# A change to a kernel

A Trainium2 kernel in raw Bass. Each change is traced through the code before it is run; then its result is given, and at the end why.

## The inputs

From the reference program:

~~~python
D_MODEL = 1024
BATCH = 1
SEQ = 256
DEPTH = 2
HEAD_DIM = 64
HGRN_WIDTH = D_MODEL // 4
HGRN_HEADS = HGRN_WIDTH // HEAD_DIM
HGRN_KEY_DIM = HEAD_DIM
HGRN_VAL_DIM = HEAD_DIM
HGRN_KEY_WIDTH = HGRN_HEADS * HGRN_KEY_DIM
HGRN_CHUNK = 64
ATTN_WIDTH = 3 * D_MODEL // 8
ATTN_HEADS = ATTN_WIDTH // HEAD_DIM
DILATED_PAIRS = ((128, 1), (512, 4), (2048, 16))
ATTN_BLOCK = 128
NUM_BUCKETS = 32
MAX_DISTANCE = 2048
SSM_WIDTH = D_MODEL - HGRN_WIDTH - ATTN_WIDTH
SSM_HEADS = SSM_WIDTH // HEAD_DIM
SSM_GROUPS = 2
SSM_STATE = 128
SSM_CONV = 4
SSM_CHUNK = 64
SSM_CONV_CH = SSM_WIDTH + 2 * SSM_GROUPS * SSM_STATE
MIX_WIDTH = HGRN_WIDTH + ATTN_WIDTH + SSM_WIDTH
IN_SIZES = (HGRN_KEY_WIDTH, HGRN_KEY_WIDTH, HGRN_WIDTH, HGRN_WIDTH, ATTN_WIDTH, ATTN_WIDTH, ATTN_WIDTH, SSM_WIDTH, SSM_CONV_CH, SSM_HEADS)
IN_COLS = 2 * HGRN_KEY_WIDTH + 2 * HGRN_WIDTH + 3 * ATTN_WIDTH + SSM_WIDTH + SSM_CONV_CH + SSM_HEADS
PEER_HEADS = 8
PEER_NKEYS = 128
PEER_DKEY = 128
def setup_inputs(seed=0):
    out = dict(first_inputs(seed))
    for name, value in second_inputs(seed + 1).items():
        if name != "x":
            out[name + "_2"] = value
    return out
def setup_inputs(seed=0):
    import zlib
    import numpy as np
    out = dict(_drawn_inputs(seed))
    spreads = {}
    factors = {'hgrn_norm_w': 6.446,
     'q_norm_w': 8.0,
     'k_norm_w': 8.0,
     'rel_bias': 3.554,
     'ssm_d': 5.503,
     'ssm_norm_w': 3.073,
     'ffn_norm_w': 8.0,
     'peer_w_query': 2.682,
     'peer_sub_keys': 2.692,
     'peer_down': 2.978,
     'peer_up': 2.681,
     'norm_mix_2': 4.598,
     'norm_ffn_2': 2.954,
     'norm_final_2': 8.21,
     'rg_conv_b_2': 3.059,
     'rg_b_a_2': 29.031,
     'rg_b_x_2': 22.028,
     'nsa_b_gate_2': 64.0,
     'nsa_pe_k_2': 64.0,
     'nsa_pe_v_2': 64.0}
    for name, (base, spread) in spreads.items():
        noise = np.random.default_rng([zlib.crc32(name.encode()), seed]).standard_normal(out[name].shape)
        drawn = base * np.exp(spread * noise) if base else spread * noise
        out[name] = jnp.asarray(drawn.astype(out[name].dtype))
    for name, factor in factors.items():
        out[name] = (out[name] * factor).astype(out[name].dtype)
    return out
~~~

## The kernel

This version passes the check below. Parts that the changes do not touch are left out, as marked.

~~~python
from contextlib import ExitStack
import numpy as np
import concourse.bass as bass
from concourse import mybir
F32 = mybir.dt.float32
U32 = mybir.dt.uint32
U8 = mybir.dt.uint8
ALU = mybir.AluOpType
ACT = mybir.ActivationFunctionType
AX = mybir.AxisListType
P = 128
T = 256
TT = T // P
D = 1024
KD = D // P
DEPTH = 2
HD = 64
SLOT = KD * 512
SLOTS = 3
EPS = 1e-6
U_I, U_G, U_Q, U_K, U_V, U_Z = 0, 256, 512, 896, 1280, 1664
AH = 6
SH = 6
SG = 2
PH = 8
TOPK = 16
NKEYS = 128
HYBRID_BLOCKS = 11
NSA_BLOCKS = 9
RG_BLOCKS_N = 7
STEPS_PEER = 128
STEPS_MLP = 32
RING = 4
NEG = -1.0e30
NUM_BUCKETS = 32
MAX_DISTANCE = 2048
NH = 16
NG = 4
NC = 15
ROWS = 64 * 3 + 384 + 6
COLS = 8 + 8 + 28 + 7
class Chain:
    def __init__(self, eng, sem):
        self.eng, self.sem, self.n = eng, sem, 0
    def add(self, ins):
        self.n += 1
        ins.then_inc(self.sem, 1)
    def sync(self):
        self.eng.wait_ge(self.sem, self.n)
    def link(self, ins):
        self.add(ins)
        self.sync()
def program(nc, I, out):
    ctx = ExitStack()
    with ctx:
        def sb(n, s, d=F32):
            return ctx.enter_context(nc.sbuf_tensor(n, s, d))
        ring = sb("weight_ring", [P, SLOTS * SLOT])
        X = sb("residual", [P, TT, D])
        HT = sb("hidden_T", [P, KD, T])
        arena = sb("arena", [P, 32768])
        ident = sb("identity", [P, P])
# ... lines 63 to 65 left out
        iota = sb("iota_row", [P, P])
        pcol = sb("column_params", [P, COLS])
        prow = sb("row_params", [P, ROWS])
        pdt = sb("dt_params", [SH, 4])
        lball = sb("lower_bounds", [P, DEPTH, 2])
        lb = sb("lower_bound_now", [P, 2, 2])
        subk = sb("sub_keys_T", [P, NKEYS])
        stat = sb("statistics", [P, 256])
        zrow = sb("zeros", [P, 512])
        bank = [ctx.enter_context(nc.psum_tensor(f"bank{i}", [P, 512], F32)) for i in range(8)]
        class Places:
            def __init__(self, at=0):
                self.at = at
            def __call__(self, *dims):
# ... lines 80 to 88 left out
        at = Places()
        QC, FC = at(512), at(512)
        U = at(TT, 2048)
        XC = at(7, T)
        DT = at(T)
        MIX = at(TT, D)
        MIXERS_AT = at.at
        GE, LC, BC, KEY = at(512), at(512), at(512), at(512)
        reset = at(512)
        EX = at(8, 512)
        QL, KL = at(2, 512), at(2, 512)
        AD = at(TT, 4, P)
        AX01 = at(4, P)
        OH, OS, GS = at(TT, 4, HD), at(TT, 4, HD), at(TT, 4, HD)
        at2 = Places(MIXERS_AT)
        TOEP = at2(AH, T)
        QK, SQ = at2(TT, 12, HD), at2(TT, 12, HD)
        QKT = at2(6, T)
        PR = at2(AH, 384)
        PT = at2(AH, 3, P)
        at3 = Places(MIXERS_AT)
        XV, XA = at3(7, T), at3(7, T)
        XS, XD = at3(TT, SH, HD), at3(TT, SH, HD)
        DEC = at3(SH, 384)
        SC = at3(SH, 384)
        GT = at3(SG, 384)
        ones, dtv, cum, tmp1, tmp2, tmp3, tmp4 = (at3(T) for _ in range(7))
        sel = at3(SH, P)
        YS, YQ, ZS = at3(TT, 384), at3(TT, 384), at3(TT, 384)
        at4 = Places()
        XN = at4(TT, D)
        JUNK = at4(TT, D)
        QT = at4(PH, T)
        S1 = at4(TT, 16, NKEYS)
        S2 = at4(TT, 16, NKEYS)
        V16, I16, I16F = at4(TT, 16, 16), at4(TT, 16, 16), at4(TT, 16, 16)
        CAND, CAND2 = at4(TT, PH, 256), at4(TT, PH, 256)
        TS, POS, PA, PB = at4(TT, PH, 16), at4(TT, PH, 16), at4(TT, PH, 16), at4(TT, PH, 16)
        N1, N2 = at4(TT, PH, 16), at4(TT, PH, 16)
        PAF, PBF = at4(TT, PH, 16), at4(TT, PH, 16)
        EQ = at4(TT, PH, 16, 16)
        at5 = Places(2 * TT * D)
        YG, XB, XR, RG_R, RG_I, RG_T, RG_V, RG_A = (at5(KD, T) for _ in range(8))
        rcol = at5(80)
# ... lines 133 to 135 left out
        ZC = at6(4, T)
        KS = at6(2, NG, T)
        VS = at6(2, TT, 256)
        GATE = at6(TT, 48)
        GV = at6(NH, 6)
        SB = at6(2, 800)
        PTN = at6(2, 1024)
        OA = at6(TT, D)
# ... lines 144 to 147 left out
        HID = at6(2, 2, 30)
        CBIAS = at6(4)
        KC = at6(60)
        VC = at6(4, HD)
        ncol = at6(16)
        nrow = at6(48 + D)
        WT = arena[:, :].rearrange("p (n t) -> p n t", t=T)
        scratch = ring[:, 2 * SLOT:3 * SLOT]
        IT = scratch[:, 0:768].rearrange("p (w t) -> p w t", t=T)
        OH1 = scratch[:, 768:768 + 1024].rearrange("p (s n) -> p s n", n=P)
        OH2 = scratch[:, 1792:1792 + 1024].rearrange("p (s n) -> p s n", n=P)
        act_g = scratch[:, 768:1280].rearrange("p (s n) -> p s n", n=T)
        act_c = scratch[:, 1280:2304].rearrange("p (s n) -> p s n", n=T)
        SST = stat[:, 0:24]
        names = (
            "block_loaded0 block_loaded1 block_loaded2 params_loaded sel_loaded gate_bank_free "
            "norm_squares norm_mean norm_root norm_scaled norm_turned norm_hidden "
            "proj_done proj_out_act proj_out_dve "
            "gate_exp forget_ready log_forget level_exponent level_decay level_qk level_scores level_kept "
# ... lines 167 to 170 left out
            "xs_turned xs_ready cum_rows decay_exponent decay_ready decayed_scores ssm_product z_silu ssm_mean ssm_root "
            "mix_turned mix_T out_added "
            "key_scores scores_copied gate_bent gate_exp_ready choice_ready choice_turned choice_T "
            "onehots_ready gates_product zeros_ready "
            "step_loaded0 step_loaded1 step_loaded2 step_loaded3 step_used hidden_ready hidden_act hidden_gated "
            "stream_added stage_done act_chain dve_chain pe_chain "
            "rg_gates rg_gate_act rg_half rg_tanh rg_root_in rg_root rg_state "
# ... lines 178 to 180 left out
        S = {n: ctx.enter_context(nc.semaphore(n)) for n in names}
        const_loaded = ctx.enter_context(nc.semaphore("const_loaded"))
        bias_product = ctx.enter_context(nc.semaphore("bias_product"))
        masks_ready = ctx.enter_context(nc.semaphore("masks_ready"))
        bounds_exp = ctx.enter_context(nc.semaphore("bounds_exp"))
        bounds_done = ctx.enter_context(nc.semaphore("bounds_done"))
        bias_ready = ctx.enter_context(nc.semaphore("bias_ready"))
        bias_stored = ctx.enter_context(nc.semaphore("bias_stored"))
        section_done = ctx.enter_context(nc.semaphore("section_done"))
        section_open = ctx.enter_context(nc.semaphore("section_open"))
        section_passed = ctx.enter_context(nc.semaphore("section_passed"))
        out_stored = ctx.enter_context(nc.semaphore("out_stored"))
        toep_dram = nc.dram_tensor("distance_bias_scratch", (AH, 384), F32, kind="Internal").ap()
        block = ctx.enter_context(nc.Block())
        def section_end(eng, n):
            eng.drain().then_inc(section_done, 1)
            eng.wait_ge(section_open, n + 1)
            eng.sem_inc(section_passed, 1)
        class Stages:
            def __init__(self, eng):
                self.eng, self.n = eng, 0
            def end(self):
                self.n += 1
                self.eng.drain().then_inc(S["stage_done"], 1)
                self.eng.wait_ge(S["stage_done"], 3 * self.n)
                self.eng.drain()
        @block.sync
        def _(sp):
            def dense(blocks, load):
                for b in range(blocks):
                    if b >= SLOTS:
                        sp.wait_ge(S["proj_done"], 2 * (b - SLOTS + 1))
                    s = b % SLOTS
                    sp.dma_start(ring[:, s * SLOT:(s + 1) * SLOT], load(b)).then_inc(S[f"block_loaded{s}"], 16)
            def stream(blocks, steps, load):
                sp.wait_ge(S["proj_done"], 2 * blocks)
                for r in range(RING):
                    sp.dma_start(ring[:, r * 2048:(r + 1) * 2048], load(r)).then_inc(S[f"step_loaded{r}"], 16)
                with sp.Fori(1, steps // RING) as it:
                    for r in range(RING):
                        sp.wait_ge(S["step_used"], it * RING + (r - RING + 1))
                        sp.dma_start(ring[:, r * 2048:(r + 1) * 2048], load(it * RING + r)).then_inc(
                            S[f"step_loaded{r}"], 16)
            def section_clear(n):
                sp.wait_ge(section_done, n * 3 + 3)
                sp.sem_inc(section_passed, 1)
                for name in names:
                    sp.sem_clear(S[name])
                sp.drain().then_inc(section_open, 1)
            for dst, name in ((ident, "c_ident"), (arena[:, 30300:31324].rearrange("p (l t) -> p l t", t=P), "c_masks"), (causal, "c_causal"), (anti, "c_anti"),
                              (iota, "c_iota"), (lball, "lower_bounds_in")):
                sp.dma_start(dst[:], I[name]).then_inc(const_loaded, 16)
            sp.dma_start(X[:], I["x"].rearrange("b (t p) d -> p (b t) d", p=P)).then_inc(const_loaded, 16)
            sp.dma_start(arena[0:NUM_BUCKETS + 1, 31600:31600 + AH], I["rel_bias_aug"]).then_inc(const_loaded, 16)
            sp.dma_start(arena[0:NUM_BUCKETS + 1, 31700:31700 + 384], I["c_bucket"]).then_inc(const_loaded, 16)
            sp.wait_ge(bias_ready, 1)
            sp.dma_start(toep_dram, arena[0:AH, 32200:32200 + 384]).then_inc(bias_stored, 16)
            sp.wait_ge(bias_stored, 16)
            with sp.Fori(0, DEPTH) as l:
                dense(HYBRID_BLOCKS, lambda b: I["dense_h"][l, b])
                stream(HYBRID_BLOCKS, STEPS_PEER, lambda i: I["experts"][l, i])
                section_clear(l)
            dense(RG_BLOCKS_N, lambda b: I["dense_rg"][b])
            stream(RG_BLOCKS_N, STEPS_MLP, lambda i: I["mlp"][0, i])
            section_clear(DEPTH)
            dense(NSA_BLOCKS, lambda b: I["dense_nsa"][b])
            stream(NSA_BLOCKS, STEPS_MLP, lambda i: I["mlp"][1, i])
            sp.wait_ge(S["final_out"], TT)
            sp.dma_start(out["y"].rearrange("b (t p) d -> p (b t) d", p=P), XN).then_inc(out_stored, 16)
            sp.wait_ge(out_stored, 16)
        @block.tensor
        def _(pe):
            mm = nc.tensor.matmul
            stages = Stages(pe)
            def turn(o, i, n=P):
                return nc.tensor.transpose(o, i, ident[0:n, 0:n])
            def norm(count):
                for tt in range(TT):
                    pe.wait_ge(S["norm_scaled"], count * TT + tt + 1)
                    for kq in range(2):
                        for k in range(4):
                            last = turn(bank[tt * 2 + kq][:, k * P:(k + 1) * P],
                                        XN[:, tt, (kq * 4 + k) * P:(kq * 4 + k + 1) * P])
                        last.then_inc(S["norm_turned"], 1)
# ... lines 265 to 329 left out
            def hybrid():
# ... lines 331 to 439 left out
                                      start=True, stop=True)
                            if h % 4 == 3:
                                last.then_inc(S["key_scores"], 1)
                pe.wait_ge(S["choice_ready"], 3)
                for w, src in enumerate((N1, N2, TS)):
                    for tt in range(TT):
                        last = turn(bank[w][:, tt * P:(tt + 1) * P], src[:, tt, :, :].rearrange("p a b -> p (a b)"))
                    last.then_inc(S["choice_turned"], 1)
                stages.end()
                with pe.Fori(0, T // 8) as it:
                    for half in range(2):
                        pe.wait_ge(S["onehots_ready"], it * 2 + (half + 1))
                        for j in range(4):
                            last = mm(bank[half][:, j * P:(j + 1) * P], OH1[:, half * 4 + j, :], OH2[:, half * 4 + j, :],
                                      start=True, stop=True)
                        last.then_inc(S["gates_product"], 1)
                stages.end()
                stream(STEPS_PEER)
            with pe.Fori(0, DEPTH) as l:
                hybrid()
                section_end(pe, l)
            stages.n = 0
# ... lines 462 to 478 left out
            pe.sem_inc(S["proj_done"], 2)
# ... lines 480 to 525 left out
            pe.sem_inc(S["proj_done"], 2)
# ... lines 527 to 586 left out
            norm(1)
            pe.wait_ge(S["norm_hidden"], 8)
            stream(STEPS_MLP)
        @block.scalar
        def _(act):
            A = nc.scalar.activation
            stages = Stages(act)
            chain = Chain(act, S["act_chain"])
            def norm(count):
                for tt in range(TT):
                    A(JUNK[:, tt, :], X[:, tt, :], ACT.Square, accum_out=SST[:, tt:tt + 1]).then_inc(S["norm_squares"], 1)
                act.wait_ge(S["norm_mean"], count + 1)
                A(SST[:, 4:6], SST[:, 2:4], ACT.Sqrt).then_inc(S["norm_root"], 1)
# ... lines 600 to 610 left out
            def hybrid(l):
# ... lines 612 to 666 left out
                for n in range(8):
                    act.wait_ge(S["key_scores"], n + 1)
                    h0, c = n // 2 % 2 * 4, n % 2
                    A(S1[:, n // 4, :, :].rearrange("p (h c) n -> p h c n", c=2)[:, h0:h0 + 4, c, :],
                      bank[n][:].rearrange("p (h n) -> p h n", h=4), ACT.Copy).then_inc(S["scores_copied"], 1)
                act.wait_ge(S["gate_bent"], 1)
                A(CAND[:, :, :, 0:16], TS[:], ACT.Exp).then_inc(S["gate_exp_ready"], 1)
                for w in range(3):
                    act.wait_ge(S["choice_turned"], w + 1)
                    A(IT[:, w, :], bank[w][:, 0:T], ACT.Copy).then_inc(S["choice_T"], 1)
                stages.end()
                act.sem_inc(S["gate_bank_free"], 2)
                with act.Fori(0, T // 8) as it:
                    for half in range(2):
                        act.wait_ge(S["gates_product"], it * 2 + (half + 1))
                        A(WT[:, :, bass.ds(it * 8 + half * 4, 4)], bank[half][:].rearrange("p (t n) -> p n t", t=4),
                          ACT.Copy).then_inc(S["gate_bank_free"], 1)
                stages.end()
                stream_act(STEPS_PEER, ACT.Gelu_apprx_tanh)
            def stream_act(steps, func):
                with act.Fori(0, steps // RING) as it:
                    for r in range(RING):
                        act.wait_ge(S["hidden_ready"], it * RING + (r + 1))
                        A(act_g[:, r % 2, :], bank[r % 2][:, 0:T], func).then_inc(S["hidden_act"], 1)
            with act.Fori(0, DEPTH) as l:
                hybrid(l)
                section_end(act, l)
            stages.n = 0
            act.dma_start(rcol, I["cols_rg"]).then_inc(S["params_loaded"], 16)
            norm(0)
            for b in range(2):
# ... lines 698 to 775 left out
        def _(dve):
            V = nc.vector
# ... lines 778 to 780 left out
            def bc(ap, shape):
                return ap.broadcast_to(shape)
            def norm(count, weights):
                dve.wait_ge(S["norm_squares"], 2 * count + 2)
                V.tensor_scalar(SST[:, 2:4], SST[:, 0:2], 1.0 / D, EPS, ALU.mult, ALU.add).then_inc(S["norm_mean"], 1)
                dve.wait_ge(S["norm_root"], count + 1)
                link(V.reciprocal(SST[:, 6:8], SST[:, 4:6]))
                for tt in range(TT):
                    V.tensor_scalar(XN[:, tt, :], X[:, tt, :], SST[:, 6 + tt:7 + tt], None, ALU.mult).then_inc(
                        S["norm_scaled"], 1)
                turned_out(S["norm_turned"], S["norm_hidden"], 4 * count, weights)
# ... lines 792 to 824 left out
            dve.wait_ge(bounds_done, 3)
            V.reciprocal(lo, lo).then_inc(bounds_done, 1)
            dve.wait_ge(bounds_done, 4)
            V.tensor_tensor(lball[:, 1, :], lball[:, 1, :], lo, ALU.mult).then_inc(bounds_done, 1)
            V.memset(lball[:, 0, :], 0.0).then_inc(bounds_done, 1)
            dve.wait_ge(bounds_done, 6)
            dve.wait_ge(masks_ready, 1)
            dve.wait_ge(bias_product, 1)
            V.tensor_copy(arena[0:AH, 32200:32200 + 384], bank[0][0:AH, 0:384]).then_inc(bias_ready, 1)
            dve.wait_ge(bias_ready, 1)
            def hybrid(l):
                V.memset(zrow[:], 0.0).then_inc(S["zeros_ready"], 1)
                dve.wait_ge(S["params_loaded"], 64)
                link(V.tensor_copy(lb[:, 0, :], lball[:, bass.ds(l, 1), :].rearrange("p a b -> p (a b)")))
                link(V.tensor_scalar(lb[:, 1, :], lb[:, 0, :], -1.0, 1.0, ALU.mult, ALU.add))
                norm(0, pcol[:, 0:8])
                out_half(0, FC)
# ... lines 842 to 1038 left out
                    add(V.max(V16[:, a, b, 0:8], S1[:, a, b, :]))
                sync()
                for a, b in rowsn:
                    add(V.match_replace(S2[:, a, b, :], V16[:, a, b, 0:8], S1[:, a, b, :], -3.0e38))
                    add(V.max_index(i16[:, a, b, 0:8], V16[:, a, b, 0:8], S1[:, a, b, :]))
                sync()
                for a, b in rowsn:
                    add(V.max(V16[:, a, b, 8:16], S2[:, a, b, :]))
                sync()
                for a, b in rowsn:
                    add(V.max_index(i16[:, a, b, 8:16], V16[:, a, b, 8:16], S2[:, a, b, :]))
                sync()
                add(V.tensor_copy(I16F[:], i16))
                for tt in range(TT):
# ... lines 1053 to 1060 left out
                    add(V.max(TS[:, a, b, 0:8], CAND[:, a, b, :]))
                sync()
                for a, b in rowsc:
                    add(V.match_replace(CAND2[:, a, b, :], TS[:, a, b, 0:8], CAND[:, a, b, :], -3.0e38))
                    add(V.max_index(pos[:, a, b, 0:8], TS[:, a, b, 0:8], CAND[:, a, b, :]))
                sync()
                for a, b in rowsc:
                    add(V.max(TS[:, a, b, 8:16], CAND2[:, a, b, :]))
                sync()
                for a, b in rowsc:
                    add(V.max_index(pos[:, a, b, 8:16], TS[:, a, b, 8:16], CAND2[:, a, b, :]))
                sync()
                N1f, N2f = N1[:].rearrange("p a b c -> p (a b) c"), N2[:].rearrange("p a b c -> p (a b) c")
                tsf = TS[:].rearrange("p a b c -> p (a b) c")
# ... lines 1075 to 1089 left out
                    V.tensor_reduce(n, eq, AX.X, ALU.add).then_inc(S["choice_ready"], 1)
# ... lines 1091 to 1094 left out
                link(V.reciprocal(stat[:, 32:48], SST[:, 0:16]))
                V.tensor_tensor(TS[:], ge, bc(stat[:, 32:48].rearrange("p (a b) -> p a b", a=2).unsqueeze(3), [P, 2, PH, 16]),
                                ALU.mult).then_inc(S["choice_ready"], 1)
                stages.end()
                with dve.Fori(0, T // 8) as it:
                    for half in range(2):
                        dve.wait_ge(S["gate_bank_free"], it * 2 + (half + 1))
                        for j in range(4):
                            t = it * 8 + (half * 4 + j)
                            V.tensor_scalar(OH1[:, half * 4 + j, :], iota[:], IT[:, 0, bass.ds(t, 1)], None, ALU.is_equal)
                            last = V.tensor_scalar(OH2[:, half * 4 + j, :], iota[:], IT[:, 1, bass.ds(t, 1)], IT[:, 2, bass.ds(t, 1)],
                                                   ALU.is_equal, ALU.mult)
                        last.then_inc(S["onehots_ready"], 1)
                stages.end()
                stream_dve(STEPS_PEER, True)
            def add_rows(first):
                n = 0
                for b in (first, first + 1):
                    for tt in range(TT):
                        dve.wait_ge(S["proj_done"], 2 * b + 1 + tt)
                        c0 = (b - first) * 512
                        n += 1
                        V.tensor_tensor(X[:, tt, c0:c0 + 512], X[:, tt, c0:c0 + 512], bank[4 + 2 * (b % 2) + tt][:],
                                        ALU.add).then_inc(S["out_added"], 1)
                    dve.wait_ge(S["out_added"], n)
                    dve.sem_inc(S["proj_out_dve"], 1)
# ... lines 1121 to 1129 left out
                    tt, c0 = o // 2, (o % 2) * 512
                    V.tensor_tensor(X[:, tt, c0:c0 + 512], X[:, tt, c0:c0 + 512], bank[4 + o][:], ALU.add).then_inc(
                        S["stream_added"], 1)
            with dve.Fori(0, DEPTH) as l:
                hybrid(l)
                section_end(dve, l)
            stages.n = 0
# ... lines 1137 to 1277 left out
def constants():
# ... lines 1279 to 1281 left out
    c["c_iota"] = np.tile(np.arange(P, dtype=np.float32), (P, 1))
# ... lines 1283 to 1308 left out
def blocks_of(w, n=512):
    rows, cols = w.shape
    pad = -cols % n
    if pad:
        w = np.concatenate([w, np.zeros((rows, pad), w.dtype)], 1)
    v = w.reshape(KD, P, (cols + pad) // n, n).transpose(2, 1, 0, 3)
    return v.reshape(-1, P, KD * n)
def by_column(v):
    return v.reshape(-1, P).T
def layouts(a):
# ... lines 1319 to 1323 left out
                             for l in range(DEPTH)])
    m["cols_h"] = np.stack([np.concatenate([
        by_column(a["attn_norm_w"][l]), by_column(a["ffn_norm_w"][l]),
        a["ssm_conv_w"][l].reshape(4, 7, P).transpose(2, 1, 0).reshape(P, 28), by_column(a["ssm_conv_b"][l])], 1) for l in range(DEPTH)])
    m["rows_h"] = np.concatenate([a["hgrn_norm_w"], a["q_norm_w"], a["k_norm_w"], a["ssm_norm_w"], a["ssm_d"]], 1)
    m["dts_h"] = np.stack([a["ssm_dt_bias"], a["ssm_a_log"]], 2)
    m["subk_h"] = a["peer_sub_keys"].transpose(0, 1, 3, 2).reshape(DEPTH, P, NKEYS)
    down = a["peer_down"].reshape(DEPTH, NKEYS, NKEYS, KD, P).transpose(0, 2, 4, 3, 1).reshape(DEPTH, NKEYS, P, D)
    up = a["peer_up"].reshape(DEPTH, NKEYS, NKEYS, D).transpose(0, 2, 1, 3)
    m["experts"] = np.concatenate([down, up], 3)
    gates = np.concatenate([a["rg_w_a_2"][0], a["rg_w_x_2"][0]], 2).reshape(D, 512)
    m["dense_rg"] = np.concatenate([blocks_of(a["rg_w_in_2"][0]), blocks_of(gates), blocks_of(a["rg_w_out_2"][0])])
    m["cols_rg"] = np.concatenate([
# ... lines 1337 to 1347 left out
    up = a["mlp_w_up_2"].reshape(2, KD, P, f, P).transpose(0, 3, 2, 1, 4).reshape(2, f, P, D)
    m["mlp"] = np.concatenate([up, a["mlp_w_down_2"].reshape(2, f, P, D)], 3)
    return {k: np.ascontiguousarray(v) for k, v in m.items()}
def kernel(**inputs):
# ... lines 1352 to 1355 left out
    ins = {n: nc.dram_tensor("in_" + n, a.shape, mybir.dt.from_np(a.dtype), kind="ExternalInput").ap() for n, a in arrays.items()}
    y = nc.dram_tensor("y_out", (1, T, D), F32, kind="ExternalOutput").ap()
# ... lines 1358 to 1361 left out
~~~

## The check

Each version is built for the chip and then run in the instruction-level simulator with its race detector on. The run must end, and the outputs must be finite and agree with the reference within bounds. A version can fail by a data race, a semaphore race, a deadlock, NaN or inf, wrong values, a read of memory that it has not written, or a refusal by the build. The simulator fills memory that was never written with NaN and refuses most reads of bytes that still belong to an earlier tile. The race detector takes semaphore waits and drains, with what follows from them, as order. Queue order serves between TensorE's matmuls and transposes, except in the row-tile case below; on another engine it does not order a compute instruction's write after an earlier compute instruction's read, whatever the distance. It also counts as data races, when nothing orders them, two engines on one PSUM bank and 32-partition quadrant, reads included; two matmuls from different row tiles of one tiling mode into one bank and quadrant; and two Pool instructions in which different Q7 cores both read or both write the same 16 partitions, the cores being counted from each operand's start partition. A wait on an engine's compute instruction covers its earlier compute instructions. Most reads of SBUF or PSUM bytes last written under another tensor's name are refused, padding included.

## Change 1, to the kernel above

~~~diff
--- before.py
+++ after.py
@@ -28,7 +28,6 @@
 HYBRID_BLOCKS = 11
 NSA_BLOCKS = 9
 RG_BLOCKS_N = 7
-STEPS_PEER = 128
 STEPS_MLP = 32
 RING = 4
 NEG = -1.0e30
@@ -38,7 +37,14 @@
 NG = 4
 NC = 15
 ROWS = 64 * 3 + 384 + 6
-COLS = 8 + 8 + 28 + 7
+COLS = 8 + 8 + 28 + 7 + 1
+DT_TOK = 192
+GT_TOK = T - DT_TOK
+HALF = NKEYS // 2
+GROUPS = DT_TOK // 8
+TILES = GT_TOK * PH * TOPK // P
+GBUF = 3
+PAIRS = NKEYS
 class Chain:
     def __init__(self, eng, sem):
         self.eng, self.sem, self.n = eng, sem, 0
@@ -72,6 +78,11 @@
         subk = sb("sub_keys_T", [P, NKEYS])
         stat = sb("statistics", [P, 256])
         zrow = sb("zeros", [P, 512])
+        fold = sb("fold_halves", [P, GT_TOK])
+        pack = sb("choice_pack", [P, 2, P])
+        picked = sb("choice_by_pair", [P, 2, TILES])
+        adot = sb("pair_dots", [P, 8])
+        cpair = sb("pair_weights", [P, 8])
         bank = [ctx.enter_context(nc.psum_tensor(f"bank{i}", [P, 512], F32)) for i in range(8)]
         class Places:
             def __init__(self, at=0):
@@ -118,15 +129,22 @@
         at4 = Places()
         XN = at4(TT, D)
         JUNK = at4(TT, D)
-        QT = at4(PH, T)
-        S1 = at4(TT, 16, NKEYS)
-        S2 = at4(TT, 16, NKEYS)
+        HACT = arena[:, 0:NKEYS * DT_TOK].rearrange("p (n t) -> p n t", t=DT_TOK)
+        OT = arena[:, 0:KD * DT_TOK].rearrange("p (k t) -> p k t", t=DT_TOK)
+        at4 = Places(HALF * DT_TOK)
+        CAND = at4(TT, PH, 256)
         V16, I16, I16F = at4(TT, 16, 16), at4(TT, 16, 16), at4(TT, 16, 16)
-        CAND, CAND2 = at4(TT, PH, 256), at4(TT, PH, 256)
         TS, POS, PA, PB = at4(TT, PH, 16), at4(TT, PH, 16), at4(TT, PH, 16), at4(TT, PH, 16)
         N1, N2 = at4(TT, PH, 16), at4(TT, PH, 16)
         PAF, PBF = at4(TT, PH, 16), at4(TT, PH, 16)
-        EQ = at4(TT, PH, 16, 16)
+        assert at4.at <= NKEYS * DT_TOK
+        at4 = Places(NKEYS * DT_TOK)
+        PAIR = at4(GBUF, 2 * D)
+        ACC, GX = at4(D), at4(D)
+        at4 = Places(NKEYS * DT_TOK)
+        S1 = at4(TT, 16, NKEYS)
+        QT = at4(PH, T)
+        EQ = Places(NKEYS * DT_TOK)(TT, PH, 16, 16)
         at5 = Places(2 * TT * D)
         YG, XB, XR, RG_R, RG_I, RG_T, RG_V, RG_A = (at5(KD, T) for _ in range(8))
         rcol = at5(80)
@@ -151,16 +169,15 @@
         VC = at6(4, HD)
         ncol = at6(16)
         nrow = at6(48 + D)
-        WT = arena[:, :].rearrange("p (n t) -> p n t", t=T)
         scratch = ring[:, 2 * SLOT:3 * SLOT]
-        IT = scratch[:, 0:768].rearrange("p (w t) -> p w t", t=T)
-        OH1 = scratch[:, 768:768 + 1024].rearrange("p (s n) -> p s n", n=P)
-        OH2 = scratch[:, 1792:1792 + 1024].rearrange("p (s n) -> p s n", n=P)
+        IT = scratch[:, 0:3 * DT_TOK].rearrange("p (w t) -> p w t", t=DT_TOK)
+        OH1 = scratch[:, 576:576 + 2048].rearrange("p (s t n) -> p s t n", s=2, n=P)
+        OH2 = scratch[:, 2624:2624 + 1024].rearrange("p (s t n) -> p s t n", s=2, n=HALF)
         act_g = scratch[:, 768:1280].rearrange("p (s n) -> p s n", n=T)
         act_c = scratch[:, 1280:2304].rearrange("p (s n) -> p s n", n=T)
         SST = stat[:, 0:24]
         names = (
-            "block_loaded0 block_loaded1 block_loaded2 params_loaded sel_loaded gate_bank_free "
+            "block_loaded0 block_loaded1 block_loaded2 params_loaded sel_loaded "
             "norm_squares norm_mean norm_root norm_scaled norm_turned norm_hidden "
             "proj_done proj_out_act proj_out_dve "
             "gate_exp forget_ready log_forget level_exponent level_decay level_qk level_scores level_kept "
@@ -171,7 +188,8 @@
             "xs_turned xs_ready cum_rows decay_exponent decay_ready decayed_scores ssm_product z_silu ssm_mean ssm_root "
             "mix_turned mix_T out_added "
             "key_scores scores_copied gate_bent gate_exp_ready choice_ready choice_turned choice_T "
-            "onehots_ready gates_product zeros_ready "
+            "onehots_ready gates_product zeros_ready hidden_kept gated routing_done pack_ready "
+            "pair_dot pair_act pair_weight pair_added pair_rows down_done down_copied back_turned "
             "step_loaded0 step_loaded1 step_loaded2 step_loaded3 step_used hidden_ready hidden_act hidden_gated "
             "stream_added stage_done act_chain dve_chain pe_chain "
             "rg_gates rg_gate_act rg_half rg_tanh rg_root_in rg_root rg_state "
@@ -189,6 +207,8 @@
         section_done = ctx.enter_context(nc.semaphore("section_done"))
         section_open = ctx.enter_context(nc.semaphore("section_open"))
         section_passed = ctx.enter_context(nc.semaphore("section_passed"))
+        pack_moved = ctx.enter_context(nc.semaphore("pack_moved"))
+        pair_loaded = [ctx.enter_context(nc.semaphore(f"pair_loaded{i}")) for i in range(GBUF)]
         out_stored = ctx.enter_context(nc.semaphore("out_stored"))
         toep_dram = nc.dram_tensor("distance_bias_scratch", (AH, 384), F32, kind="Internal").ap()
         block = ctx.enter_context(nc.Block())
@@ -221,8 +241,18 @@
                         sp.wait_ge(S["step_used"], it * RING + (r - RING + 1))
                         sp.dma_start(ring[:, r * 2048:(r + 1) * 2048], load(it * RING + r)).then_inc(
                             S[f"step_loaded{r}"], 16)
+            def peer(blocks, load):
+                for i in range(PAIRS):
+                    r = i % RING
+                    if i < RING:
+                        sp.wait_ge(S["proj_done"], 2 * blocks - 2 + i // 2 * 2)
+                    elif i < PAIRS // 2 + RING:
+                        sp.wait_ge(S["hidden_ready"], 2 * (i - RING + 1))
+                    else:
+                        sp.wait_ge(S["step_used"], i - RING + 1 - PAIRS // 2)
+                    sp.dma_start(ring[:, r * 2048:(r + 1) * 2048], load(i)).then_inc(S[f"step_loaded{r}"], 16)
             def section_clear(n):
-                sp.wait_ge(section_done, n * 3 + 3)
+                sp.wait_ge(section_done, n * 4 + 4)
                 sp.sem_inc(section_passed, 1)
                 for name in names:
                     sp.sem_clear(S[name])
@@ -236,9 +266,9 @@
             sp.wait_ge(bias_ready, 1)
             sp.dma_start(toep_dram, arena[0:AH, 32200:32200 + 384]).then_inc(bias_stored, 16)
             sp.wait_ge(bias_stored, 16)
-            with sp.Fori(0, DEPTH) as l:
+            for l in range(DEPTH):
                 dense(HYBRID_BLOCKS, lambda b: I["dense_h"][l, b])
-                stream(HYBRID_BLOCKS, STEPS_PEER, lambda i: I["experts"][l, i])
+                peer(HYBRID_BLOCKS, lambda i: I["experts"][l, i])
                 section_clear(l)
             dense(RG_BLOCKS_N, lambda b: I["dense_rg"][b])
             stream(RG_BLOCKS_N, STEPS_MLP, lambda i: I["mlp"][0, i])
@@ -440,22 +470,82 @@
                                       start=True, stop=True)
                             if h % 4 == 3:
                                 last.then_inc(S["key_scores"], 1)
+                pe.wait_ge(S["hidden_kept"], 2)
+                for k in range(KD):
+                    for rep in range(2):
+                        last = mm(bank[5 + k // 4][64 * rep:64 * rep + 64, (k % 4) * P:(k % 4 + 1) * P], HT[:, k, DT_TOK:T], ident[:],
+                                  start=True, stop=True)
+                last.then_inc(S["pair_rows"], 1)
+                peer()
+            def peer():
+                gate_bank = lambda n: bank[(2, 3, 4)[n % 3] if n < GROUPS else (2, 3, 0)[n % 3]]
+                def hidden(s):
+                    i = s // 2
+                    pe.wait_ge(S[f"step_loaded{i % RING}"], 16 * (i // RING + 1))
+                    pe.wait_ge(S["hidden_kept"], s + 1)
+                    w = ring[:, (i % RING) * 2048 + (s % 2) * 1024:(i % RING) * 2048 + (s % 2 + 1) * 1024]
+                    for k in range(KD):
+                        last = mm(bank[s % 2][:, 0:DT_TOK], w[:, k * P:(k + 1) * P], HT[:, k, 0:DT_TOK],
+                                  start=k == 0, stop=k == KD - 1)
+                    last.then_inc(S["hidden_ready"], 1)
+                def gates(n):
+                    pe.wait_ge(S["onehots_ready"], n + 1)
+                    if n >= 3:
+                        pe.wait_ge(S["gated"], n - 2)
+                    if n >= GROUPS:
+                        pe.wait_ge(S["hidden_kept"], NKEYS + 2)
+                    for j in range(8):
+                        last = mm(gate_bank(n)[:, j * HALF:(j + 1) * HALF], OH1[:, n % 2, j, :], OH2[:, n % 2, j, :],
+                                  start=True, stop=True)
+                    last.then_inc(S["gates_product"], 1)
+                def back(s):
+                    i = NKEYS // 2 + s // 2
+                    pe.wait_ge(S[f"step_loaded{i % RING}"], 16 * (i // RING + 1))
+                    w = ring[:, (i % RING) * 2048 + (s % 2) * 1024:(i % RING) * 2048 + (s % 2 + 1) * 1024]
+                    for k in range(KD):
+                        last = mm(bank[4 + k // 2][:, (k % 2) * DT_TOK:(k % 2 + 1) * DT_TOK], w[:, k * P:(k + 1) * P], HACT[:, s, :],
+                                  start=s == 0 and k % 2 == 0, stop=s == NKEYS - 1, skip_group_check=True)
+                    if s % 2:
+                        last.then_inc(S["step_used"], 1)
+                    return last
+                for s in range(48):
+                    hidden(s)
                 pe.wait_ge(S["choice_ready"], 3)
                 for w, src in enumerate((N1, N2, TS)):
-                    for tt in range(TT):
-                        last = turn(bank[w][:, tt * P:(tt + 1) * P], src[:, tt, :, :].rearrange("p a b -> p (a b)"))
-                    last.then_inc(S["choice_turned"], 1)
-                stages.end()
-                with pe.Fori(0, T // 8) as it:
-                    for half in range(2):
-                        pe.wait_ge(S["onehots_ready"], it * 2 + (half + 1))
-                        for j in range(4):
-                            last = mm(bank[half][:, j * P:(j + 1) * P], OH1[:, half * 4 + j, :], OH2[:, half * 4 + j, :],
-                                      start=True, stop=True)
-                        last.then_inc(S["gates_product"], 1)
-                stages.end()
-                stream(STEPS_PEER)
-            with pe.Fori(0, DEPTH) as l:
+                    turn(bank[2 + w][:, 0:P], src[:, 0, :, :].rearrange("p a b -> p (a b)"))
+                    turn(bank[2 + w][:, P:DT_TOK], src[0:DT_TOK - P, 1, :, :].rearrange("p a b -> p (a b)"),
+                         DT_TOK - P).then_inc(S["choice_turned"], 1)
+                for s in range(48, HALF):
+                    hidden(s)
+                n = 0
+                for s in range(HALF, NKEYS):
+                    hidden(s)
+                    while n < GROUPS and s >= HALF + 1 + int(2.45 * n):
+                        gates(n)
+                        n += 1
+                pe.wait_ge(S["gated"], GROUPS)
+                for s in range(HALF):
+                    back(s)
+                    while n < 2 * GROUPS and s >= 1 + int(2.45 * (n - GROUPS)):
+                        gates(n)
+                        n += 1
+                pe.wait_ge(S["gated"], 2 * GROUPS)
+                for s in range(HALF, NKEYS):
+                    last = back(s)
+                pe.wait_ge(S["step_used"], PAIRS // 2)
+                pe.sem_inc(S["down_done"], 1)
+                pe.wait_ge(S["down_copied"], 4)
+                for k in range(KD):
+                    last = turn(bank[k // 4][:, (k % 4) * P:(k % 4 + 1) * P], OT[:, k, 0:P])
+                last.then_inc(S["back_turned"], 1)
+                for k in range(KD):
+                    turn(bank[2 + k // 4][0:DT_TOK - P, (k % 4) * P:(k % 4 + 1) * P], OT[:, k, P:DT_TOK])
+                pe.wait_ge(S["pair_added"], TILES)
+                for q in range(2):
+                    last = mm(bank[2 + q][DT_TOK - P:P, :], fold[:], ACC[:, q * 512:(q + 1) * 512], start=True, stop=True)
+                last.then_inc(S["back_turned"], 1)
+            for l in range(DEPTH):
+                stages.n = 0
                 hybrid()
                 section_end(pe, l)
             stages.n = 0
@@ -587,6 +677,22 @@
             norm(1)
             pe.wait_ge(S["norm_hidden"], 8)
             stream(STEPS_MLP)
+        @block.gpsimd
+        def _(pool):
+            for l in range(DEPTH):
+                pool.wait_ge(S["pack_ready"], 1)
+                lo = DT_TOK - P
+                for h in range(2):
+                    pool.dma_start(picked[64 * h:64 * h + 64, :, :], pack[lo:P, :, h * TILES:(h + 1) * TILES]).then_inc(pack_moved, 16)
+                pool.wait_ge(pack_moved, 32 * (l + 1))
+                for j in range(TILES):
+                    if j >= GBUF:
+                        pool.wait_ge(S["pair_added"], j - GBUF + 1)
+                    pool.indirect_dma_start(PAIR[:, j % GBUF, :], None, I["expert_rows"],
+                                            bass.IndirectOffsetOnAxis(ap=picked[:, 0, j:j + 1].bitcast(U32), axis=0)).then_inc(
+                                                pair_loaded[j % GBUF], 16)
+                section_end(pool, l)
+            section_end(pool, DEPTH)
         @block.scalar
         def _(act):
             A = nc.scalar.activation
@@ -669,26 +775,49 @@
                     h0, c = n // 2 % 2 * 4, n % 2
                     A(S1[:, n // 4, :, :].rearrange("p (h c) n -> p h c n", c=2)[:, h0:h0 + 4, c, :],
                       bank[n][:].rearrange("p (h n) -> p h n", h=4), ACT.Copy).then_inc(S["scores_copied"], 1)
+                act.wait_ge(S["scores_copied"], 8)
+                act.sem_inc(S["hidden_kept"], 2)
+                act.wait_ge(S["pair_rows"], 1)
+                for q in range(2):
+                    A(GX[:, q * 512:(q + 1) * 512], bank[5 + q][:], ACT.Copy).then_inc(S["pair_rows"], 1)
+                def hidden(s):
+                    act.wait_ge(S["hidden_ready"], s + 1)
+                    A(HACT[:, s, :], bank[s % 2][:, 0:DT_TOK], ACT.Gelu_apprx_tanh).then_inc(S["hidden_kept"], 1)
+                def pair(j):
+                    act.wait_ge(S["pair_dot"], j + 1)
+                    u = j % 6
+                    A(cpair[:, u:u + 1], adot[:, u:u + 1], ACT.Gelu_apprx_tanh).then_inc(S["pair_act"], 1)
+                    act.wait_ge(S["pair_act"], j + 1)
+                    A(cpair[:, u:u + 1], cpair[:, u:u + 1], ACT.Copy, scale=picked[:, 1, j:j + 1]).then_inc(S["pair_weight"], 1)
+                for s in range(48):
+                    hidden(s)
                 act.wait_ge(S["gate_bent"], 1)
                 A(CAND[:, :, :, 0:16], TS[:], ACT.Exp).then_inc(S["gate_exp_ready"], 1)
                 for w in range(3):
                     act.wait_ge(S["choice_turned"], w + 1)
-                    A(IT[:, w, :], bank[w][:, 0:T], ACT.Copy).then_inc(S["choice_T"], 1)
-                stages.end()
-                act.sem_inc(S["gate_bank_free"], 2)
-                with act.Fori(0, T // 8) as it:
-                    for half in range(2):
-                        act.wait_ge(S["gates_product"], it * 2 + (half + 1))
-                        A(WT[:, :, bass.ds(it * 8 + half * 4, 4)], bank[half][:].rearrange("p (t n) -> p n t", t=4),
-                          ACT.Copy).then_inc(S["gate_bank_free"], 1)
-                stages.end()
-                stream_act(STEPS_PEER, ACT.Gelu_apprx_tanh)
+                    A(IT[:, w, :], bank[2 + w][:, 0:DT_TOK], ACT.Copy).then_inc(S["choice_T"], 1)
+                for s in range(48, HALF):
+                    hidden(s)
+                act.wait_ge(S["routing_done"], 1)
+                j = 0
+                for s in range(HALF, NKEYS):
+                    hidden(s)
+                    while j < GROUPS and s >= HALF + 2 + int(2.45 * (j + 1)):
+                        pair(j)
+                        j += 1
+                for j in range(GROUPS, TILES):
+                    pair(j)
+                act.wait_ge(S["down_done"], 1)
+                for q in range(2):
+                    A(OT[:, 2 * q:2 * q + 2, :].rearrange("p a b -> p (a b)"), bank[4 + q][:, 0:2 * DT_TOK], ACT.Copy).then_inc(
+                        S["down_copied"], 1)
             def stream_act(steps, func):
                 with act.Fori(0, steps // RING) as it:
                     for r in range(RING):
                         act.wait_ge(S["hidden_ready"], it * RING + (r + 1))
                         A(act_g[:, r % 2, :], bank[r % 2][:, 0:T], func).then_inc(S["hidden_act"], 1)
-            with act.Fori(0, DEPTH) as l:
+            for l in range(DEPTH):
+                stages.n = 0
                 hybrid(l)
                 section_end(act, l)
             stages.n = 0
@@ -827,7 +956,8 @@
             dve.wait_ge(bounds_done, 4)
             V.tensor_tensor(lball[:, 1, :], lball[:, 1, :], lo, ALU.mult).then_inc(bounds_done, 1)
             V.memset(lball[:, 0, :], 0.0).then_inc(bounds_done, 1)
-            dve.wait_ge(bounds_done, 6)
+            V.tensor_tensor(fold[:], ident[:, 0:GT_TOK], ident[:, GT_TOK:P], ALU.add).then_inc(bounds_done, 1)
+            dve.wait_ge(bounds_done, 7)
             dve.wait_ge(masks_ready, 1)
             dve.wait_ge(bias_product, 1)
             V.tensor_copy(arena[0:AH, 32200:32200 + 384], bank[0][0:AH, 0:384]).then_inc(bias_ready, 1)
@@ -835,7 +965,7 @@
             def hybrid(l):
                 V.memset(zrow[:], 0.0).then_inc(S["zeros_ready"], 1)
                 dve.wait_ge(S["params_loaded"], 64)
-                link(V.tensor_copy(lb[:, 0, :], lball[:, bass.ds(l, 1), :].rearrange("p a b -> p (a b)")))
+                link(V.tensor_copy(lb[:, 0, :], lball[:, l, :]))
                 link(V.tensor_scalar(lb[:, 1, :], lb[:, 0, :], -1.0, 1.0, ALU.mult, ALU.add))
                 norm(0, pcol[:, 0:8])
                 out_half(0, FC)
@@ -1039,14 +1169,16 @@
                     add(V.max(V16[:, a, b, 0:8], S1[:, a, b, :]))
                 sync()
                 for a, b in rowsn:
-                    add(V.match_replace(S2[:, a, b, :], V16[:, a, b, 0:8], S1[:, a, b, :], -3.0e38))
                     add(V.max_index(i16[:, a, b, 0:8], V16[:, a, b, 0:8], S1[:, a, b, :]))
                 sync()
                 for a, b in rowsn:
-                    add(V.max(V16[:, a, b, 8:16], S2[:, a, b, :]))
+                    add(V.match_replace(S1[:, a, b, :], V16[:, a, b, 0:8], S1[:, a, b, :], -3.0e38))
                 sync()
                 for a, b in rowsn:
-                    add(V.max_index(i16[:, a, b, 8:16], V16[:, a, b, 8:16], S2[:, a, b, :]))
+                    add(V.max(V16[:, a, b, 8:16], S1[:, a, b, :]))
+                sync()
+                for a, b in rowsn:
+                    add(V.max_index(i16[:, a, b, 8:16], V16[:, a, b, 8:16], S1[:, a, b, :]))
                 sync()
                 add(V.tensor_copy(I16F[:], i16))
                 for tt in range(TT):
@@ -1061,14 +1193,16 @@
                     add(V.max(TS[:, a, b, 0:8], CAND[:, a, b, :]))
                 sync()
                 for a, b in rowsc:
-                    add(V.match_replace(CAND2[:, a, b, :], TS[:, a, b, 0:8], CAND[:, a, b, :], -3.0e38))
                     add(V.max_index(pos[:, a, b, 0:8], TS[:, a, b, 0:8], CAND[:, a, b, :]))
                 sync()
                 for a, b in rowsc:
-                    add(V.max(TS[:, a, b, 8:16], CAND2[:, a, b, :]))
+                    add(V.match_replace(CAND[:, a, b, :], TS[:, a, b, 0:8], CAND[:, a, b, :], -3.0e38))
                 sync()
                 for a, b in rowsc:
-                    add(V.max_index(pos[:, a, b, 8:16], TS[:, a, b, 8:16], CAND2[:, a, b, :]))
+                    add(V.max(TS[:, a, b, 8:16], CAND[:, a, b, :]))
+                sync()
+                for a, b in rowsc:
+                    add(V.max_index(pos[:, a, b, 8:16], TS[:, a, b, 8:16], CAND[:, a, b, :]))
                 sync()
                 N1f, N2f = N1[:].rearrange("p a b c -> p (a b) c"), N2[:].rearrange("p a b c -> p (a b) c")
                 tsf = TS[:].rearrange("p a b c -> p (a b) c")
@@ -1095,18 +1229,69 @@
                 link(V.reciprocal(stat[:, 32:48], SST[:, 0:16]))
                 V.tensor_tensor(TS[:], ge, bc(stat[:, 32:48].rearrange("p (a b) -> p a b", a=2).unsqueeze(3), [P, 2, PH, 16]),
                                 ALU.mult).then_inc(S["choice_ready"], 1)
-                stages.end()
-                with dve.Fori(0, T // 8) as it:
-                    for half in range(2):
-                        dve.wait_ge(S["gate_bank_free"], it * 2 + (half + 1))
-                        for j in range(4):
-                            t = it * 8 + (half * 4 + j)
-                            V.tensor_scalar(OH1[:, half * 4 + j, :], iota[:], IT[:, 0, bass.ds(t, 1)], None, ALU.is_equal)
-                            last = V.tensor_scalar(OH2[:, half * 4 + j, :], iota[:], IT[:, 1, bass.ds(t, 1)], IT[:, 2, bass.ds(t, 1)],
-                                                   ALU.is_equal, ALU.mult)
-                        last.then_inc(S["onehots_ready"], 1)
-                stages.end()
-                stream_dve(STEPS_PEER, True)
+                dve.wait_ge(S["choice_ready"], 3)
+                lo = DT_TOK - P
+                pk = slice(lo, P)
+                link(V.scalar_tensor_tensor(pack[pk, 1, :], N1[pk, 1, :, :].rearrange("p a b -> p (a b)"), float(NKEYS),
+                                            N2[pk, 1, :, :].rearrange("p a b -> p (a b)"), ALU.mult, ALU.add))
+                link(V.tensor_scalar(pack[pk, 0, :].bitcast(U32), pack[pk, 1, :], pcol[pk, COLS - 1:COLS], None, ALU.add))
+                link(V.tensor_copy(pack[pk, 1, :], TS[pk, 1, :, :].rearrange("p a b -> p (a b)")))
+                dve.sem_inc(S["pack_ready"], 1)
+                dve.wait_ge(S["choice_T"], 3)
+                dve.sem_inc(S["routing_done"], 1)
+                gate_bank = lambda n: bank[(2, 3, 4)[n % 3] if n < GROUPS else (2, 3, 0)[n % 3]]
+                def onehots(n):
+                    g, half = n % GROUPS, n // GROUPS
+                    if n >= 2:
+                        dve.wait_ge(S["gates_product"], n - 1)
+                    it = IT[:, :, 8 * g:8 * g + 8].unsqueeze(3)
+                    V.tensor_tensor(OH1[:, n % 2, :, :], bc(iota[:].unsqueeze(1), [P, 8, P]), bc(it[:, 0], [P, 8, P]), ALU.is_equal)
+                    e = OH2[:, n % 2, :, :]
+                    link(V.tensor_tensor(e, bc(iota[:, half * HALF:(half + 1) * HALF].unsqueeze(1), [P, 8, HALF]),
+                                         bc(it[:, 1], [P, 8, HALF]), ALU.is_equal))
+                    V.tensor_tensor(e, e, bc(it[:, 2], [P, 8, HALF]), ALU.mult).then_inc(S["onehots_ready"], 1)
+                def keep(n):
+                    g, half = n % GROUPS, n // GROUPS
+                    dve.wait_ge(S["gates_product"], n + 1)
+                    dve.wait_ge(S["hidden_kept"], 2 + HALF * (half + 1))
+                    h = HACT[:, half * HALF:(half + 1) * HALF, 8 * g:8 * g + 8]
+                    V.tensor_tensor(h, h, gate_bank(n)[:].rearrange("p (t n) -> p n t", t=8), ALU.mult).then_inc(S["gated"], 1)
+                def dot(j):
+                    n = len(range(j % GBUF, TILES, GBUF)) * l
+                    dve.wait_ge(pair_loaded[j % GBUF], 16 * (n + j // GBUF + 1))
+                    rows = PAIR[:, j % GBUF, 0:D]
+                    V.tensor_tensor_reduce(out=rows, in0=rows, in1=GX, scale=1.0, scalar=0.0, op0=ALU.mult, op1=ALU.add,
+                                           accum_out=adot[:, j % 6:j % 6 + 1]).then_inc(S["pair_dot"], 1)
+                def weigh(j):
+                    dve.wait_ge(S["pair_weight"], j + 1)
+                    rows, c = PAIR[:, j % GBUF, D:2 * D], cpair[:, j % 6:j % 6 + 1]
+                    if j == 0:
+                        V.tensor_scalar(ACC, rows, c, None, ALU.mult).then_inc(S["pair_added"], 1)
+                    else:
+                        dve.wait_ge(S["pair_added"], j)
+                        V.scalar_tensor_tensor(ACC, rows, c, ACC, ALU.mult, ALU.add).then_inc(S["pair_added"], 1)
+                dve.wait_ge(S["pair_rows"], 3)
+                for n in range(2 * GROUPS):
+                    onehots(n)
+                    if n:
+                        keep(n - 1)
+                    dot(n)
+                    if n:
+                        weigh(n - 1)
+                keep(2 * GROUPS - 1)
+                for j in range(2 * GROUPS, TILES):
+                    dot(j)
+                    weigh(j - 1)
+                weigh(TILES - 1)
+                dve.wait_ge(S["down_done"], 1)
+                for q in range(2, 4):
+                    V.tensor_copy(OT[:, 2 * q:2 * q + 2, :].rearrange("p a b -> p (a b)"), bank[4 + q][:, 0:2 * DT_TOK]).then_inc(
+                        S["down_copied"], 1)
+                for tt in range(TT):
+                    dve.wait_ge(S["back_turned"], tt + 1)
+                    for q in range(2):
+                        V.tensor_tensor(X[:, tt, q * 512:(q + 1) * 512], X[:, tt, q * 512:(q + 1) * 512], bank[2 * tt + q][:],
+                                        ALU.add).then_inc(S["stream_added"], 1)
             def add_rows(first):
                 n = 0
                 for b in (first, first + 1):
@@ -1130,7 +1315,9 @@
                     tt, c0 = o // 2, (o % 2) * 512
                     V.tensor_tensor(X[:, tt, c0:c0 + 512], X[:, tt, c0:c0 + 512], bank[4 + o][:], ALU.add).then_inc(
                         S["stream_added"], 1)
-            with dve.Fori(0, DEPTH) as l:
+            for l in range(DEPTH):
+                stages.n = 0
+                chain.n = 0
                 hybrid(l)
                 section_end(dve, l)
             stages.n = 0
@@ -1324,13 +1511,16 @@
                              for l in range(DEPTH)])
     m["cols_h"] = np.stack([np.concatenate([
         by_column(a["attn_norm_w"][l]), by_column(a["ffn_norm_w"][l]),
-        a["ssm_conv_w"][l].reshape(4, 7, P).transpose(2, 1, 0).reshape(P, 28), by_column(a["ssm_conv_b"][l])], 1) for l in range(DEPTH)])
+        a["ssm_conv_w"][l].reshape(4, 7, P).transpose(2, 1, 0).reshape(P, 28), by_column(a["ssm_conv_b"][l]),
+        np.full((P, 1), l * NKEYS * NKEYS, np.float32)], 1) for l in range(DEPTH)])
     m["rows_h"] = np.concatenate([a["hgrn_norm_w"], a["q_norm_w"], a["k_norm_w"], a["ssm_norm_w"], a["ssm_d"]], 1)
     m["dts_h"] = np.stack([a["ssm_dt_bias"], a["ssm_a_log"]], 2)
     m["subk_h"] = a["peer_sub_keys"].transpose(0, 1, 3, 2).reshape(DEPTH, P, NKEYS)
     down = a["peer_down"].reshape(DEPTH, NKEYS, NKEYS, KD, P).transpose(0, 2, 4, 3, 1).reshape(DEPTH, NKEYS, P, D)
     up = a["peer_up"].reshape(DEPTH, NKEYS, NKEYS, D).transpose(0, 2, 1, 3)
-    m["experts"] = np.concatenate([down, up], 3)
+    pairs = lambda v: v.reshape(DEPTH, NKEYS // 2, 2, P, D).transpose(0, 1, 3, 2, 4).reshape(DEPTH, NKEYS // 2, P, 2 * D)
+    m["experts"] = np.concatenate([pairs(down), pairs(up)], 1)
+    m["expert_rows"] = np.concatenate([a["peer_down"].reshape(-1, D), a["peer_up"].reshape(-1, D)], 1)
     gates = np.concatenate([a["rg_w_a_2"][0], a["rg_w_x_2"][0]], 2).reshape(D, 512)
     m["dense_rg"] = np.concatenate([blocks_of(a["rg_w_in_2"][0]), blocks_of(gates), blocks_of(a["rg_w_out_2"][0])])
     m["cols_rg"] = np.concatenate([
~~~

### Trace

1. Hunks in order.
   - Constants: STEPS_PEER goes; DT_TOK=192, GT_TOK=64, HALF=64, GROUPS=24, TILES=64·8·16/128=64, GBUF=3, PAIRS=128, COLS=52.
   - SBUF: fold, pack, picked, adot, cpair added. Arena: HACT, OT, CAND, PAIR, ACC, GX, S1, QT, EQ placed anew; S2, CAND2, WT dropped. Scratch: IT, OH1, OH2 resized.
   - Semaphores: gate_bank_free goes; hidden_kept through back_turned, pack_moved and pair_loaded[3] come.
   - sp: `peer`; section count 3 becomes 4. PE: pair rows, hidden, gates, back, final turns.
   - A Pool block appears. act: hidden, pair, down copies. dve: in-place match_replace, pack, onehots, keep, dot, weigh.
   - Layer loops unrolled; layouts of cols_h, experts, expert_rows.

2. SBUF space. Printed sizes: ring 49152, X 8192, HT 8192, arena 131072, the rest around 7 KiB, new tensors 1856 bytes. About 201 KiB of 208; lines 63 to 65 are unseen, though they were already paid for. Growth is small.

3. Arena map in floats. HACT 0..24576; CAND 12288..16384; V16, I16, I16F to 17920; TS..PB to 18944; N1, N2 to 19456; PAF, PBF to 19968. PAIR 24576..30720, ACC to 31744, GX to 32768. S1 and EQ 24576..28672, QT to 30720. Mixer views end at or below 24576, so QT meets no mixer bytes.

4. Can hidden activations overwrite routing data? s<64 ends at 12288, below CAND. s≥64 is behind `act.wait_ge(S["routing_done"], 1)`, which DVE raises after `choice_ready` 3, three links and `choice_T` 3. PE's turns of N1, N2, TS lie behind choice_turned. XN at 0..2048 was read by PE before the queries. Closed.

5. PAIR over S1, EQ, QT: Pool starts at `pack_ready` 1, after the EQ reductions completed (choice_ready 3) and after the scores were copied from products of QT. EQ over S1: DVE writes EQ after the `sync()` behind the last max_index. In-place match_replace has max_index synced in front of it, so indices 0..7 come from unmodified scores.

6. Weight ring. i=0,1 wait proj_done 20: block 9 in slot 0 (floats 0..4096) is finished. i=2,3 wait 22: block 10 in slot 1. i=4 waits hidden_ready 2, which is steps s=0,1. i=67 waits 128. i=68 waits step_used 1, raised at back(1), step 64. i=127 waits 60, step 123. Step_loaded waits 16·(i//4+1) agree. Scratch is slot 2, untouched by the stream.

7. Banks. Key scores occupy 0..7; PE passes `hidden_kept` 2 only after scores_copied 8. hidden(s) waits s+1 = 2+(s-2)+1, so the activation of s-2 is done with bank s%2. Pair rows use 5 and 6 at partitions 0 and 64, each a start/stop product; act copies them before hidden(0). Turns go to 2, 3, 4; DVE waits choice_T 3 before raising onehots. gates(n) waits gated n-2, so keep(n-3) freed the bank. n=26 takes bank 0 behind hidden_kept 130. back starts after gated 24, so bank 4 is free.

8. Back accumulation: start at s=0 for even k clears the bank's bits; odd k then overwrites at clear bits on columns 192..384, as the Trainium skill on PSUM says a matmul without `first_mm` does. Gate products stay in other banks.

9. Is there a cycle between PE, act, DVE and Pool? PE issues gates(n) at s=65+int(2.45n). It needs onehots(n), hence weigh(n-2), hence pair(n-2), which act runs after hidden(66+int(2.45(n-1))). For n=10: act needs s=88, PE is at 89. For n=23: act 119, PE 121. int(2.45n) grows by at least 2 per step, so PE has always issued enough. pair(23) falls at s=124, gates(23) at 121, gates(47) at back 57; all counts drain. dot(j) needs load j, which needs pair_added j-2, that is weigh(j-3), earlier on DVE. No cycle.

10. Small slots. adot and cpair use j%6: dot(j) follows weigh(j-2), which waited pair_weight j-1; act's write of cpair follows pair_dot j+1, which covers earlier weighs. Gelu then Copy in place is separated by pair_act. ACC is chained by pair_added. PAIR reuse waits for the weigh, which covers the dot.

11. Pool DMAs. Two copies move pack[64:128] to picked, wait 32·(l+1), the full count of both. picked partition 64h+t, column j is pair 64h+j; GX row 64h+t is token 192+t. fold[p,m]=1 for p%64=m sums both halves. Index N1·128+N2+16384·l is below 2^24, exact in fp32, and matches expert_rows. pair_loaded is never cleared: 22, 21, 21 loads per layer agree with `len(range(...))*l`. act's read of picked follows through pair_dot.

12. One-hots: the n%2 slot waits gates_product n-1; OH2 is linked before its in-place multiply. HACT[n1, n2, t] times the bank view "p (t n) -> p n t" matches; one PSUM input per instruction.

13. Tail. down_done follows step_used 64, so OT may replace HACT. act takes banks 4, 5, DVE 6, 7; PE waits down_copied 4. Turns fill 0, 1, then 2, 3 at partitions 0..63; fold products fill 64..127 after pair_added 64. DVE adds tt=0 from 0, 1 at back_turned 1 and tt=1 from 2, 3 at 2. No shared bank.

14. Sections. Pool ends sections 0, 1, 2, so waits of 4, 8, 12 are met by four engines; each names-clear follows every drain. stages.end is removed twice on each of three engines, so 3·n still balances.

15. Unrolled counters. DVE resets `chain.n`; act resets only stages.n. If act's unseen hybrid lines linked on act_chain, layer 1 would wait too high a count. Printed act hybrid code never uses chain, and the printed start of act's next section, after the same clear, has no reset either. Lines 612 to 666 are left out, so this stays open. The same holds for unseen uses of local names such as `lo` or `keep` inside hybrid.

16. Weighing: no printed line yields a fault. The riskiest new access is the gather into PAIR over S1, EQ and QT, closed by `pool.wait_ge(S["pack_ready"], 1)`, with slot reuse closed by `pool.wait_ge(S["pair_added"], j - GBUF + 1)`. The remaining doubt is act's chain counter in unseen lines, which would be a hang. The forecast is a pass.

Verdict before the run: it passes the check (chance of passing: 72 in 100).

### Result

The version passed the check. It also gave the right result on a Trainium2 chip.

## Why change 1 passed

A near version failed with a semaphore race:

~~~text
SemaphoreRace: Pool (I-6797) drains, which waits for semaphore $175 pack_moved to reach 64, the software DGE's count for the DMAs it queued on it, but the semaphore is at 32 after being decremented or cleared without a dma_reset: on hardware Pool is still waiting (dma_reset the semaphore before clearing it).
~~~

From that version to this one (the hunks that bear on the fault; 5 others are left out):

~~~diff
--- before.py
+++ after.py
@@ -189,6 +189,6 @@
             "mix_turned mix_T out_added "
             "key_scores scores_copied gate_bent gate_exp_ready choice_ready choice_turned choice_T "
-            "onehots_ready gates_product zeros_ready hidden_kept gated routing_done pack_ready pack_moved "
-            "pair_loaded0 pair_loaded1 pair_loaded2 pair_dot pair_act pair_weight pair_added pair_rows down_done down_copied back_turned "
+            "onehots_ready gates_product zeros_ready hidden_kept gated routing_done pack_ready "
+            "pair_dot pair_act pair_weight pair_added pair_rows down_done down_copied back_turned "
             "step_loaded0 step_loaded1 step_loaded2 step_loaded3 step_used hidden_ready hidden_act hidden_gated "
             "stream_added stage_done act_chain dve_chain pe_chain "
@@ -208,4 +208,6 @@
         section_open = ctx.enter_context(nc.semaphore("section_open"))
         section_passed = ctx.enter_context(nc.semaphore("section_passed"))
+        pack_moved = ctx.enter_context(nc.semaphore("pack_moved"))
+        pair_loaded = [ctx.enter_context(nc.semaphore(f"pair_loaded{i}")) for i in range(GBUF)]
         out_stored = ctx.enter_context(nc.semaphore("out_stored"))
         toep_dram = nc.dram_tensor("distance_bias_scratch", (AH, 384), F32, kind="Internal").ap()
@@ -677,10 +680,10 @@
         @block.gpsimd
         def _(pool):
-            with pool.Fori(0, DEPTH) as l:
+            for l in range(DEPTH):
                 pool.wait_ge(S["pack_ready"], 1)
                 lo = DT_TOK - P
                 for h in range(2):
-                    pool.dma_start(picked[64 * h:64 * h + 64, :, :], pack[lo:P, :, h * TILES:(h + 1) * TILES]).then_inc(S["pack_moved"], 16)
-                pool.wait_ge(S["pack_moved"], 32)
+                    pool.dma_start(picked[64 * h:64 * h + 64, :, :], pack[lo:P, :, h * TILES:(h + 1) * TILES]).then_inc(pack_moved, 16)
+                pool.wait_ge(pack_moved, 32 * (l + 1))
                 for j in range(TILES):
                     if j >= GBUF:
@@ -688,5 +691,5 @@
                     pool.indirect_dma_start(PAIR[:, j % GBUF, :], None, I["expert_rows"],
                                             bass.IndirectOffsetOnAxis(ap=picked[:, 0, j:j + 1].bitcast(U32), axis=0)).then_inc(
-                                                S[f"pair_loaded{j % GBUF}"], 16)
+                                                pair_loaded[j % GBUF], 16)
                 section_end(pool, l)
             section_end(pool, DEPTH)
@@ -1254,5 +1258,6 @@
                     V.tensor_tensor(h, h, gate_bank(n)[:].rearrange("p (t n) -> p n t", t=8), ALU.mult).then_inc(S["gated"], 1)
                 def dot(j):
-                    dve.wait_ge(S[f"pair_loaded{j % GBUF}"], 16 * (j // GBUF + 1))
+                    n = len(range(j % GBUF, TILES, GBUF)) * l
+                    dve.wait_ge(pair_loaded[j % GBUF], 16 * (n + j // GBUF + 1))
                     rows = PAIR[:, j % GBUF, 0:D]
                     V.tensor_tensor_reduce(out=rows, in0=rows, in1=GX, scale=1.0, scalar=0.0, op0=ALU.mult, op1=ALU.add,
~~~

The easiest place to break was the reuse of the Pool queue's DMA semaphores in the second layer. `section_clear` runs `sp.sem_clear(S[name])` over all of `names`. In the near version that list held `pack_moved` and `pair_loaded0` to `pair_loaded2`, all incremented by DMAs issued from `pool`.

Each layer issues two `pool.dma_start` copies of 16, so the software DGE's own count reaches 64 over two layers. The clear between layers left the semaphore at 32 when Pool drained, which is the message: 64 wanted, "but the semaphore is at 32 after being decremented or cleared without a dma_reset". The rule comes from the message.

The passing version allocates `pack_moved` and `pair_loaded` outside `names`, so no printed line clears them, and waits on running totals: `pool.wait_ge(pack_moved, 32 * (l + 1))`, and in `dot` `16 * (n + j // GBUF + 1)` with `n = len(range(j % GBUF, TILES, GBUF)) * l`. The slots take 22, 21 and 21 gathers per layer, so layer 1 starts from 352, 336 and 336. The three `pair_loaded` semaphores would likely have failed likewise (not run). Of the semaphores still cleared, those that printed DMAs raise (`block_loaded`, `step_loaded` and `params_loaded`) are raised by `sp` and `act` DMAs, which the skill's DMA page calls HWDGE.

The trace in hindsight. The forecast was right. Step 11 decided it: `pair_loaded` "is never cleared", 22, 21 and 21 loads per layer, and waits of 32·(l+1). It checked that the counts agree but did not say why a clear would be fatal, namely the software DGE's own count; step 14 examined the clears without that link.

Steps 2, 3 and 15 leaned on left-out lines: 63 to 65, `__call__`, and act's 612 to 666. The pass settles step 15's doubt for the simulator: unseen uses of act's `chain`, `lo` or `keep` did not stop the run. The chip run, reported separately, also gave the right result.

To carry over. When a change puts DMAs on the Pool queue inside sections whose semaphores are bulk-cleared, check each of those DMAs' semaphores that a later section reuses: for example, it gets a `dma_reset` before the clear, or it is outside the cleared list with every wait on it using a total carried across sections.
